# A change to a kernel

A Trainium2 kernel in raw Bass. Each change is traced through the code before it is run; then its result is given, and at the end why.

## The inputs

From the reference program:

~~~python
D_MODEL = 1024
BATCH = 1
SEQ = 256
DEPTH = 2
CHUNK = 64
N_MIXERS = 2
N_ATTN_LAYERS = (DEPTH + 1) // 2
N_REC_LAYERS = DEPTH // 2
N_HEADS = 16
HEAD_DIM = D_MODEL // N_HEADS
LEFT_CHUNKS = 8
BAND_CHUNKS = LEFT_CHUNKS + 1
BAND = BAND_CHUNKS * CHUNK
MAX_REL_DIST = 128
N_REL = 2 * MAX_REL_DIST + 1
NEG_INF = -1e30
D_RNN = D_MODEL
N_RG_BLOCKS = 8
RG_BLOCK = D_RNN // N_RG_BLOCKS
CONV_WIDTH = 4
RG_C = 8.0
D_FF = 4 * D_MODEL
RMS_EPS = 1e-6
N_A = DEPTH // 2
N_B = DEPTH - N_A
PLE_DIM = 256
RWKV_HEAD = 64
RWKV_HEADS = D_MODEL // RWKV_HEAD
DECAY_LORA = 64
ICLR_LORA = 64
GN_EPS = 64e-5
DIFF_HEAD = 64
DIFF_HEADS = D_MODEL // (2 * DIFF_HEAD)
ROPE_DIMS = DIFF_HEAD // 4
ROPE_THETA = 500000.0
Q_BLOCK = 128
NORM_EPS = 1e-6
SUBLN_EPS = 1e-5
_drawn_inputs = setup_inputs
def setup_inputs(seed=0):
    out = dict(first_inputs(seed))
    for name, value in second_inputs(seed + 1).items():
        if name != "x":
            out[name + "_2"] = value
    return out
def setup_inputs(seed=0):
    import zlib
    import numpy as np
    out = dict(_drawn_inputs(seed))
    spreads = {}
    factors = {'rec_b_ga': 8.0,
     'rec_b_gx': 8.0,
     'norm_post_2': 3.445,
     'a_lnx_g_2': 4.387,
     'a_lnx_b_2': 3.594,
     'kv_norm_2': 4.99,
     'b_subln_2': 6.981,
     'ple_norm_2': 3.707}
    for name, (base, spread) in spreads.items():
        noise = np.random.default_rng([zlib.crc32(name.encode()), seed]).standard_normal(out[name].shape)
        drawn = base * np.exp(spread * noise) if base else spread * noise
        out[name] = jnp.asarray(drawn.astype(out[name].dtype))
    for name, factor in factors.items():
        out[name] = (out[name] * factor).astype(out[name].dtype)
    return out
~~~

## The kernel

This version passes the check below. Parts that the changes do not touch are left out, as marked.

~~~python
from contextlib import ExitStack
import numpy as np
import concourse.bass as bass
from concourse import mybir
ALU = mybir.AluOpType
ACT = mybir.ActivationFunctionType
F32 = mybir.dt.float32
F32R = mybir.dt.float32r
AX = mybir.AxisListType
P = 128
SEQ, D = 256, 1024
NT, KT = SEQ // P, D // P
# ... lines 13 to 19 left out
REC = ["x0", "x1", "x2", "x3", "x4", "x5", "g0", "x6", "x7", "g1", "y0", "y1", "g2", "g3", "y2", "y3", "y4", "y5", "y6", "y7"]
# ... lines 21 to 27 left out
for _m in range(4 * W_TILES):
    SPLITS.append(SPLITS[-1] + (_m not in PLAIN_PIECES))
# ... lines 30 to 67 left out
def build(nc, x, w, cols, rows, consts, relt, lora1, lora2, pT, lam, out):
    with ExitStack() as ctx:
# ... lines 70 to 84 left out
        psum = ctx.enter_context(nc.psum_tensor("psum", [P, 8, HALF], F32))
# ... lines 86 to 117 left out
        S = 2048
# ... lines 119 to 139 left out
        for _i in range(T_H8 + 1):
            for _b in range(4):
                bank_ = 4 + _b if _i in SPLIT_T or _i == T_N5 else 3 if _i in (T_K, T_QB) else 6 + _b % 2
                BANK_OF.append(bank_)
                PREVIOUS.append(_last.get(bank_))
                _last[bank_] = len(BANK_OF) - 1
                ACT_BANKS.append(ACT_BANKS[-1] + (_i in SPLIT_T or _b % 2 == 0))
                DVE_BANKS.append(DVE_BANKS[-1] + (_i in SPLIT_T or _b % 2 == 1))
# ... lines 148 to 152 left out
        def hold_clock(bank, n, square=None):
# ... lines 154 to 272 left out
        state_filled, state_ready, ys_filled, y_sq, y_var, y_root, y_ready, bv_ready, y_cent = (
            sem(n) for n in ("state_filled", "state_ready", "ys_filled", "y_sq", "y_var", "y_root", "y_ready",
                             "bv_ready", "y_cent"))
# ... lines 276 to 340 left out
        def pe_piece_of_tile(pe, n, i, bank, lhs, t):
            m = 4 * n + i
            tt = slice(t * P, (t + 1) * P)
            for j in range(2):
                k = 2 * i + j
                pairs = parts([x_[:, k, tt] for x_ in lhs], (high(m, 2, HALF)[:, j, :], low(m, 2, HALF)[:, j, :]))
                for q, (a, b) in enumerate(pairs):
                    ins = nc.tensor.matmul(psum[:, bank + t, :], a, b, start=(k == 0 and q == 0), stop=(k == KT - 1 and q == 2))
            return ins
        def pe_chunk(pe, n, c, lhs, banks_free, ready=None):
            for i in range(4):
                piece_ready(pe, 4 * n + i)
                if ready is not None:
                    ready(i)
                if i == 0 and banks_free is not None:
                    banks_free(pe, c)
                pe_piece(pe, n, i, 2 * (c % 2), lhs)
        def pe_linear(pe, first, chunks, lhs, banks_free=None, ready=None):
            for c in range(chunks):
                pe_chunk(pe, first + c, c, lhs, banks_free, ready if c == 0 else None)
        def pe_feature_tile(pe, m, out, ready=None):
            piece_ready(pe, m)
            for k in range(KT):
                if ready is not None and k % 2 == 0:
                    ready(k // 2)
                for q, (a, b) in enumerate(parts((high(m, KT, P)[:, k, :], low(m, KT, P)[:, k, :]), [x_[:, k, :] for x_ in xT2])):
                    ins = nc.tensor.matmul(out, a, b, start=(k == 0 and q == 0), stop=(k == KT - 1 and q == 2))
            ins.then_inc(piece_used, 1)
        xn = view(0, NT, D)
        xb = view(2 * S, KT, SEQ + 3)
        yg, xc, rg, ig, aa, th, bb_, hs = (view(i * S, KT, SEQ) for i in (4, 5, 6, 7, 8, 9, 0, 1))
        og = xc
        sp8, nsp8, cb = little(KT), little(KT), little(KT)
        spt = [little(KT) for _ in range(5)]
        half_ga, half_gx = little(KT), little(KT)
        vN, kap, bet, kN = (view(i * S, NT, D) for i in (0, 1, 2, 3))
        Pd, Pi, Pp, aN, rN = (view(i * S, NT, D) for i in (4, 5, 6, 7, 8))
        gN, tmp1, tmp2, sg = view(S, NT, D), view(0, NT, D), view(10 * S, NT, D), view(11 * S, NT, D)
        yN = rN
        KR = view(4 * S, KT, 2, SEQ)
        bT, khT = view(6 * S, KT, SEQ), view(7 * S, KT, SEQ)
        xTs = view(XT, KT, SEQ + 1)
        dT = view(14 * S, KT, SEQ)
        xm = [view(13 * S, KT, SEQ), view(12 * S, KT, SEQ)]
        xn5 = view(4 * S, NT, D)
        lora2_sb = view(8 * S, 2, D)
        lora1_sb = view(9 * S, 2, KT, 64)
        lt = view(10 * S, 2, SEQ)
        WORK = 23040
        MN = view(10 * S, KT, 5, 64)
        M_OF, N_OF = {1: 3, 2: 0}, {0: 1, 1: 4, 2: 2}
        GR = 8
        U = [view(WORK + 4096 * b, GR, 5, HD) for b in range(2)]
        OFF = [view(WORK + 4096 * b + 2560, 2, GR, HD) for b in range(2)]
        WU = [view(WORK + 4096 * b + 2560, GR, P) for b in range(2)]
        XX = [view(WORK + 4096 * b + 3584, GR, HD) for b in range(2)]
        HF = KT // 2
        Sg = [[None] + [view(at + 256 * g, HF, 64) for g in range(3)] for at in (WORK + 8192, WORK)]
        stmp = [view(at + 768, HF, 64) for at in (WORK + 8192, WORK)]
        STATE_BANK, YS_BANKS = [3, 4], [(3, 7), (5, 6)]
        xg = view(9 * S, KT, SEQ)
        bonus_v = row[:, 0:2, :]
        bon = little(32).rearrange("p (t h) -> p t h", t=NT)
        pc = little(32).rearrange("p (f g) -> p f g", f=KT)
        nrm = [[little(16).rearrange("p (t h) -> p t h", t=NT) for _ in range(2)] for _ in range(2)]
        mu_y, vr_y, rt_y, rs_y = (little(32).rearrange("p (t h) -> p t h", t=NT) for _ in range(4))
        ge = view(5 * S, NT, D)
        pss = [little(4).rearrange("p (c t) -> p c t", c=2) for _ in range(4)]
        posted = view(6 * S, NT, D)
        pT_sb = view(7 * S, 2, SEQ)
        MIXES = ["k", "w", "a", "r", "g", "v"]
        MU = {"r": 0, "k": 1, "v": 2, "g": 3, "w": 4, "a": 5}
        mixture = {"k": xm[0], "w": view(4 * S, KT, SEQ), "a": view(5 * S, KT, SEQ), "v": xm[0], "r": xm[1], "g": xg}
        hg = view(7 * S, NT, D)
        tss = [little(4).rearrange("p (c t) -> p c t", c=2) for _ in range(3)]
        def of_tile(a, i, n, t):
            return a[:, 2 * i:2 * i + 2 * n].rearrange("p (i t) -> p i t", t=NT)[:, :, t]
        def part_added(m, t, c):
            return (h_ready, 2 * m + 2) if (t, c) == (1, 1) else (h_tile0, 3 * m + 2 * t + c + 1)
        DVE_AT = {s_: i for i, s_ in enumerate(["x0", "x1", 1, 2, 3, 4, 5, 6, 7, 8, 9, 10, 11])}
# ... lines 421 to 430 stand in the diff
            eng.wait_ge(sems[b], pp * len(table) + table[step] + 1)
        kD, vD, qD, gD = (view(i * S, NT, D) for i in (0, 1, 2, 3))
        kDT, qDT, oD, oD2 = view(4 * S, KT, SEQ), view(5 * S, KT, SEQ), view(6 * S, NT, D), view(7 * S, NT, D)
        rt = [view(8 * S + 128 * i, NT, 8, 8) for i in range(4)]
        sd = view(9 * S, 4, 384)
        pt2 = view(8 * S + 1024, 2, 384)
        lamb = view(9 * S + 1536, 4, 64)
        lamp = view(9 * S + 1792, 2, 64)
        lams, lame, nlam = little(2), little(2), little(1)
        KVQG = [(kD, 0), (qD, 0), (vD, 0), (kD, 1), (qD, 1), (vD, 1), (gD, 0), (gD, 1)]
        KVQG_BANK = [0, 2, 0, 2, 0, 0, 0, 0]
        KVQG_X = [xTb2, xT2, xTb2, xTb2, xT2, xTb2, xT2, xT2]
        FILL2 = [2, 1, 1, 2, 2, 2, 1, 1, 1, 1, 1, 1, 1, 1, 1, 1]
        FILLED2 = [sum(FILL2[:hh]) for hh in range(HEADS + 1)]
        TILE_AT2 = {2: 3, 4: 4, 7: 5, 11: 6, 15: 7}
        PAIR_AT2 = {5: (0, 0, 2), 6: (1, 0, 3), 7: (2, 1, 2), 8: (3, 1, 3)}
        PV_AT2 = {2 * g + 5 + (g >= 4): g for g in range(8)}
        LAM0 = 0.8 - 0.6 * float(np.exp(-0.3))
        rd = [little(4).rearrange("p (c t) -> p c t", c=2) for _ in range(2)]
        def mlp_order():
            yield 1, 0
            for c in range(1, 8):
                yield 1, c
                yield 2, c - 1
            yield 2, 7
        def w1_piece(m, c, f):
            return 4 * ((W_MLP0, W_MLP1)[m] + list(mlp_order()).index((1, c))) + f
        def w2_piece(m, c, f):
            return 4 * ((W_MLP0, W_MLP1)[m] + list(mlp_order()).index((2, c))) + f
        def project_act(act, c):
            dst, half = QKV[c]
            used(act, W_QKV + c)
            nc.scalar.activation(dst[:, 0, half * HALF:(half + 1) * HALF], psum[:, QKV_BANK[c], :], ACT.Copy,
                                 scale=rstd[:, 0:1]).then_inc(qkv_act, 1)
        def project_dve(dve, c):
            dst, half = QKV[c]
            used(dve, W_QKV + c)
            nc.vector.tensor_scalar(dst[:, 1, half * HALF:(half + 1) * HALF], psum[:, QKV_BANK[c] + 1, :],
                                    rstd[:, 1:2], None, ALU.mult).then_inc(qkv_dve, 1)
        def attention_act(act, split_until):
            for hh in range(HEADS + 1):
                split_until(4 * W_QKV + 12 + FILLED[min(hh, 8)] + (7 if hh < 8 else 8))
                if hh < HEADS:
                    act.wait_ge(mx_ready, hh + 1)
                    buf = sbuf_s[:, hh % 3, :]
                    nc.scalar.activation(buf[:, 0:256], buf[:, 0:256], ACT.Exp, bias=nmx[:, hh, 1:2],
                                         accum_out=sums[:, hh, 1:2])
                    nc.scalar.activation(buf[:, 256:384], buf[:, 256:384], ACT.Exp, bias=nmx[:, hh, 0:1],
                                         accum_out=sums[:, hh, 0:1]).then_inc(exp_done, 1)
                if hh + 1 in PAIR_AT and PAIR_AT[hh + 1][0] % 2 == 0:
                    i, which, b = PAIR_AT[hh + 1]
                    evacuate_pair(act, T_K, i, (qT, kT)[which], b)
                if hh + 1 in TILE_AT:
                    project_act(act, TILE_AT[hh + 1])
                if hh >= 1:
                    g = hh - 1
                    act.wait_ge(pt_filled, g + 1)
                    if g >= 2:
                        act.wait_ge(pv_done, g - 1)
                    nc.scalar.copy(sbuf_pt[:, g % 2, :], psum[:, 6 + g % 2, 0:384]).then_inc(pt_copied, 1)
        def mlp_act(act, m, split_until):
            for c in range(8):
                for b in range(2):
                    split_until(w1_piece(m, c, 2 * b + 1) + 1 + AHEAD)
                    used_piece(act, w1_piece(m, c, 2 * b + 1))
                    if c >= 1:
                        act.wait_ge(z_low, 16 * m + 2 * (c - 1) + b + 1)
                    u = slice(2 * b, 2 * b + 2)
                    nc.scalar.activation(zr[:, u, :], psum[:, 4 + 2 * (c % 2) + b, :], ACT.Relu).then_inc(z_relu, 1)
                    act.wait_ge(z_relu, 16 * m + 2 * c + b + 1)
                    if c >= 2:
                        used_piece(act, w2_piece(m, c - 2, 3))
                    nc.scalar.activation(zh[:, c % 2, u, :], zr[:, u, :], ACT.Square).then_inc(z_high, 1)
            split_until(min(w2_piece(m, 7, 0) + RING, 4 * W_RKVG))
        def head_outputs(dve, settle, g):
            dve.wait_ge(exp_done, 4 * g + 4)
            settle(nc.vector.reciprocal(rsum[:, 4 * g:4 * g + 4, :], sums[:, 4 * g:4 * g + 4, :]))
            dve.wait_ge(pv_done, 4 * g + 4)
            dst = on[:, :, 4 * g * HD:(4 * g + 4) * HD].rearrange("p t (h d) -> p h t d", d=HD)
            src = psum[:, O_BANK[g], :].rearrange("p (h t d) -> p h t d", t=NT, d=HD)
# ... lines 511 to 599 left out
        def _(pool):
# ... lines 601 to 655 left out
            for pp in range(GROUPS):
                for b in range(2):
                    core_wait(pool, core_dve, DVE_AT, pp, b, "x1")
                    nc.gpsimd.tensor_tensor(U[b][:, :, 0, :], U[b][:, :, 1, :], C("eye2").unsqueeze(1).broadcast_to([P, GR, HD]),
                                            ALU.add).then_inc(core_pool[b], 1)
                if pp == 0:
# ... lines 662 to 684 left out
            def rope(i):
# ... lines 686 to 689 left out
                x1, x2 = v[:, :, :, 0:8], v[:, :, :, 8:16]
                for d, s0, s1 in ((0, x1, cosb), (1, x2, sinb), (2, x2, cosb), (3, x1, sinb)):
                    ins = nc.gpsimd.tensor_tensor(rt[d], s0, s1, ALU.mult)
                pool_settle(ins)
                nc.gpsimd.tensor_tensor(x1, rt[0], rt[1], ALU.subtract)
# ... lines 695 to 719 left out
        def _(act):
# ... lines 721 to 806 left out
            split_until(REC_AT["x0"] + RING)
# ... lines 808 to 919 left out
            for pp in range(GROUPS):
                for s_, b in ORDER:
                    if s_ not in ACT_AT:
                        continue
                    if pp == 1 and s_ == 11 and b == 0:
                        y_square(0)
                        y_deviation(0)
                    f0, B = 4 * pp + 2 * b, 4 * b
                    core_wait(act, core_filled, PE_AT, pp, b, s_)
                    eight = lambda k: psum[:, B + k, :].rearrange("p (q n) -> p q n", q=GR)
                    if s_ == 2:
                        act.wait_ge(core_pool[b], pp + 1)
# ... lines 932 to 949 left out
                    if pp == 1 and b == 1 and s_ in (2, 4, 6, 8):
# ... lines 951 to 1094 left out
        def _(dve):
# ... lines 1096 to 1398 left out
            for pp in range(GROUPS):
                for s_, b in ORDER:
                    f0, B = 4 * pp + 2 * b, 4 * b
                    if pp == 1 and b == 1 and s_ == 1:
                        first_state(0)
                    if pp == 1 and b == 0:
# ... lines 1405 to 1411 left out
                    core_wait(dve, core_filled, PE_AT, pp, b, s_)
# ... lines 1413 to 1429 left out
                    elif s_ == 3:
                        dve.wait_ge(core_pool[b], pp + 1)
# ... lines 1432 to 1608 left out
        def _(pe):
# ... lines 1610 to 1804 left out
            def state_step(half, g):
                pe.wait_ge(state_ready, 3 * half + g)
                for f in range(HF):
                    for p0 in (0, HD):
                        n = 256 * (g - 1) + 64 * f
                        ins = nc.tensor.matmul(psum[p0:p0 + HD, STATE_BANK[half], n:n + 64], MN[p0:p0 + HD, half * HF + f, M_OF[g], :],
                                               Sg[half][g][p0:p0 + HD, f, :], start=True, stop=True)
                ins.then_inc(state_filled, 1)
# ... lines 1813 to 1824 left out
            for pp in range(GROUPS):
                for s_, b in ORDER:
                    f0, B = 4 * pp + 2 * b, 4 * b
                    dve_did = lambda st, p_=pp: core_wait(pe, core_dve, DVE_AT, p_, b, st)
                    act_did = lambda st, p_=pp: core_wait(pe, core_act, ACT_AT, p_, b, st)
# ... lines 1830 to 1846 left out
                    if isinstance(s_, str):
                        fi = int(s_[1])
                        f = f0 + fi
                        if fi == 0 and pp > 0:
                            dve_did(11, pp - 1)
                            act_did(11, pp - 1)
                        for t in range(NT):
                            for k, left in enumerate((bT, khT)):
                                for hh, c in CORNERS:
                                    hr = here[hh]
                                    ins = nc.tensor.matmul(psum[here[c], B + 2 * hh + fi, 256 * t + P * k:256 * t + P * k + P],
                                                           left[hr, f, tok(t, c)], KR[hr, f, :, tok(t, c)], start=True, stop=True)
                    elif s_ == 1:
                        dve_did("x0")
                        for fi in range(2):
                            for t in range(NT):
                                for hh, c in CORNERS:
                                    n = HD * (2 * fi + t)
                                    ins = nc.tensor.matmul(psum[here[c], B + 2 * hh, n:n + HD], KR[here[hh], f0 + fi, 0, tok(t, c)],
                                                           bT[here[hh], f0 + fi, tok(t, c)], start=True, stop=True)
                    elif s_ == 2:
                        dve_did(1)
                        both(1, X_, U1)
                        both(2, U1, X_)
                        ins = both(3, lambda fi, hh, t, q, c: u[here[c], q, 3, :], V_)
                    elif s_ == 3:
                        dve_did(2)
                        act_did(2)
                        pe.wait_ge(core_pool[b], pp + 1)
                        both(0, X_, Z_)
                        both(1, X_, U1)
                        ins = both(2, U1, X_)
                    elif s_ == 4:
                        dve_did(3)
                        act_did(3)
                        both(3, X_, Z_)
                        ins = both(2, U1, X_)
                    elif s_ == 5:
                        dve_did(4)
                        act_did(4)
                        ins = both(0, X_, Z_)
                    elif s_ in (6, 8):
                        dve_did(s_ - 1)
                        both(1, Z_, lambda fi, hh, t, q, c: C("eye2")[here[c], :])
                        ins = both(2, lambda fi, hh, t, q, c: o_[here[c], (s_ - 6) // 2, q, :], Z_)
                    elif s_ in (7, 9):
                        dve_did(s_ - 1)
                        act_did(s_ - 1)
                        ins = both(0, X_, U1)
                    elif s_ == 10:
                        dve_did(9)
                        for fi, hh, t, q in many:
                            for w_, rhs in enumerate((lambda c: kap[here[c], t, head(fi, hh)], lambda c: u[here[c], q, 3, :])):
                                for c in range(2):
                                    n = P * (q % 4) + HD * w_
                                    ins = nc.tensor.matmul(psum[here[c], B + 1 + q // 4, n:n + HD], z_(q, c), rhs(c),
                                                           start=True, stop=True)
                    else:
                        act_did(10)
                        dve_did(10)
                        if pp == 1:
                            pe.wait_ge(ys_taken, 2)
                        for fi in range(2):
                            f = f0 + fi
                            for t in range(NT):
                                for c in range(2):
                                    g = 2 * t + c
                                    for hh in range(2):
                                        w_, hd = wu[here[c], slot(fi, hh, t), :], head(fi, hh)
                                        at = lambda n: psum[here[hh], B + 2 + c, (P if c else 192) * fi + 64 * (n - 3 * c):
                                                            (P if c else 192) * fi + 64 * (n - 3 * c) + 64]
                                        if g in (1, 2):
                                            o = at(M_OF[g])
                                            nc.tensor.matmul(o, C("eye2")[here[c], :], C("eye2")[here[c], :], start=True, stop=False)
                                            nc.tensor.matmul(o, w_[:, 0:64], bet[here[c], t, hd], start=False, stop=True)
                                        if g < 3:
                                            o = at(N_OF[g])
                                            nc.tensor.matmul(o, kN[here[c], t, hd], vN[here[c], t, hd], start=True, stop=False)
                                            nc.tensor.matmul(o, bet[here[c], t, hd], w_[:, 64:128], start=False, stop=True)
                                for hh, c in CORNERS:
                                    q = slot(fi, hh, t)
                                    n = (256 if c else 0) + P * fi + HD * t
                                    nc.tensor.matmul(psum[here[hh], B + 1 + 2 * c, n:n + HD], wu[here[c], q, 0:64], u[here[c], q, 2, :],
                                                     start=True, stop=True)
                                for hh in range(2):
                                    q = slot(fi, hh, t)
                                    for c in range(2):
                                        o = psum[here[c], B, 256 * t + HD * (2 * fi + hh):256 * t + HD * (2 * fi + hh) + HD]
# ... lines 1935 to 1943 stand in the diff
                core_wait(pe, core_act, ACT_AT, GROUPS - 1, b, 11)
            def gate_piece(j, i):
                if j == 0:
                    mixed("g")(i)
                piece_ready(pe, 4 * (W_RKVG + 6 + j) + i)
                if (j, i) != (0, 0):
                    pe.wait_ge(xg_low, i + 1)
                pe_piece(pe, W_RKVG + 6 + j, i, 2 * j, xTb2 if (j, i) != (0, 0) else xg)
            core_done(0)
            gate_piece(0, 0)
            core_done(1)
            state_step(1, 1)
            gate_piece(0, 1)
            state_step(1, 2)
            gate_piece(0, 2)
            state_outputs(1)
            for n in range(3, 7):
                gate_piece(n // 4, n % 4)
            pe.wait_ge(y_ready, 1)
            pe_transposes(pe, T_YA, yN, blocks=(0, 1))
            gate_piece(1, 3)
            def embed_pe(tile, e_n, T):
                pe.wait_ge(lor_landed, 48 + 16 * e_n)
                hold_clock(4, 3)
                pe.wait_ge(part_sq, 8 * e_n + 4)
                pe.wait_ge(part_gain, 4 * e_n + 4)
                for k in range(2):
                    m = 4 * tile + k
                    piece_ready(pe, m)
                    piece_ready(pe, m + 2)
                    for c in range(2):
                        for t in range(NT):
                            ins = nc.tensor.matmul(psum[:, 2 * c + t, :], pT_sb[:, k, t * P:(t + 1) * P],
                                                   raw(m)[:, c * HALF:(c + 1) * HALF], start=(k == 0), stop=(k == 1))
                    ins.then_inc(piece_used, 2 * k + 1)
                pe_transposes(pe, T, h, h_halves(pe, 6 + e_n))
                for i in range(4):
                    piece_ready(pe, 4 * (tile + 1) + i)
                    for t in range(NT):
                        bank_out(pe, 4 * T + max(i, t))
                        ins = pe_piece_of_tile(pe, tile + 1, i, 4, xT2, t)
                    ins.then_inc(piece_used, 1)
                for t in range(NT):
                    for i in range(4):
                        piece_ready(pe, 4 * (tile + 2) + i)
                        ins = pe_piece_of_tile(pe, tile + 2, i, 6, xT2, t)
                        if t == 1:
                            ins.then_inc(piece_used, 1)
                    if t == 0:
                        ins.then_inc(gate_pass, 1)
            def out_piece(first, T, i):
                piece_ready(pe, 4 * first + i)
                transposed(pe, T)(i)
                pe_piece(pe, first, i, 0, xT2)
            out_piece(W_OUT_A, T_YA, 0)
            pe.wait_ge(y_ready, 2)
            pe_transposes(pe, T_YA, yN, blocks=(2, 3))
            for i in (1, 2, 3):
                out_piece(W_OUT_A, T_YA, i)
            pe_chunk(pe, W_OUT_A + 1, 1, xT2, None)
            embed_pe(W_PLE0, 0, T_H6)
            def token_ready(t):
                def ready(b):
                    pe.wait_ge(h_token, 2 * t + b // 2 + 1)
                    if t == 0:
                        pe.wait_ge(gate_act, max(1, b))
                return ready
            pe.wait_ge(ge_ready, 1)
            hold_clock(0, 8)
            pe_transposes_of_tile(pe, T_H7, h, 0, token_ready(0))
            hold_clock(0, 14)
            pe_transposes_of_tile(pe, T_H7, h, 1, token_ready(1))
            def kvqg_out(n):
                pe.wait_ge(kv_act, n)
                pe.wait_ge(kv_dve, min(n, 6))
            def kvqg_piece(c, i):
                piece_ready(pe, 4 * (W_KVQG + c) + i)
                pe_piece(pe, W_KVQG + c, i, KVQG_BANK[c], KVQG_X[c])
            for c in range(2):
                for i in range(4):
# ... lines 2024 to 2096 left out
def layout(inp):
    f = lambda n: np.ascontiguousarray(np.asarray(inp[n]))
    tiles = []
    def cols_tile(wm, c):
        tiles.append(wm[:, c * HALF:(c + 1) * HALF].reshape(KT, P, HALF).transpose(1, 0, 2).reshape(P, 4096))
    def rows_tile(wm, c):
        tiles.append(wm[c * HALF:(c + 1) * HALF].reshape(4, P, D).transpose(1, 0, 2).reshape(P, 4096))
    def feature_tiles(wm, c):
        tiles.append(wm[:, c * HALF:(c + 1) * HALF].reshape(KT, P, 4, P).transpose(1, 2, 0, 3).reshape(P, 4096))
# ... lines 2106 to 2112 left out
    def ple(i):
        half = f("ple_w_2")[i].reshape(2, P, D).transpose(1, 0, 2).reshape(P, 2048)
        tiles.append(np.concatenate([half, half], 1))
# ... lines 2116 to 2130 left out
    both = np.stack([gates, gates], 1).transpose(4, 0, 1, 2, 3, 5).reshape(P, 4096)
    rec |= {f"g{i}": both[:, i * PIECE:(i + 1) * PIECE] for i in range(4)}
    for n in range(5):
        tiles.append(np.concatenate([rec[name] for name in REC[4 * n:4 * n + 4]], 1))
# ... lines 2135 to 2186 left out
~~~

## The check

Each version is built for the chip and then run in the instruction-level simulator with its race detector on. The run must end, and the outputs must be finite and agree with the reference within bounds. A version can fail by a data race, a semaphore race, a deadlock, NaN or inf, wrong values, a read of memory that it has not written, or a refusal by the build. The simulator fills memory that was never written with NaN and refuses most reads of bytes that still belong to an earlier tile.

## Change 1, to the kernel above

~~~diff
--- before.py
+++ after.py
@@ -421,10 +421,8 @@
         ACT_AT = {s_: i for i, s_ in enumerate([2, 3, 4, 6, 8, 10, 11])}
         PE_AT = {s_: i for i, s_ in enumerate(["x0", "x1"] + list(range(1, 12)))}
         GROUPS = 2
-        ORDER = [("x0", 0), ("x1", 0), (1, 0), ("x0", 1), ("x1", 1)]
-        for _s in range(2, 12):
-            ORDER += [(_s, 0), (_s - 1, 1)]
-        ORDER.append((11, 1))
+        ORDER = [(_s, _b) for _b in range(2) for _s in ("x0", "x1", 1)]
+        ORDER += [(_s, _b) for _s in range(2, 12) for _b in range(2)]
         def slot(fi, hh, t):
             return 4 * hh + 2 * fi + t
         def core_wait(eng, sems, table, pp, b, step):
@@ -1935,9 +1933,9 @@
                                         nc.tensor.matmul(o, u[here[c], q, 4, :], vN[here[c], t, head(fi, hh)], start=True, stop=False)
                                         ins = nc.tensor.matmul(o, u[here[c], q, 2, :], wu[here[c], q, 64:128], start=False, stop=True)
                     ins.then_inc(core_filled[b], 1)
-                    if pp == 1 and b == 1 and s_ in (4, 5):
-                        state_step(0, s_ - 3)
-                    if pp == 1 and b == 1 and s_ == 6:
+                    if pp == 1 and b == 1 and s_ in (5, 6):
+                        state_step(0, s_ - 4)
+                    if pp == 1 and b == 1 and s_ == 7:
                         state_outputs(0)
             def core_done(b):
                 core_wait(pe, core_dve, DVE_AT, GROUPS - 1, b, 11)
~~~

### Trace

1. Hunks, in order.
 - `ORDER` is rebuilt. It sets the step order of the ACT, DVE and PE loops, and so the use of `core_filled[b]`, `core_dve`, `core_act`, banks 0-3 (b=0) and 4-7 (b=1), `U`, `OFF`, `WU` and `XX`.
 - On PE, `state_step(0, 1)` and `state_step(0, 2)` move from after (4,1) and (5,1) to after (5,1) and (6,1). `state_outputs(0)` moves from after (6,1) to after (7,1). These touch `state_ready`, `state_filled`, bank 3 and `YS_BANKS[0]` = (3, 7).

2. Orders expanded.
 - Old: x0/0, x1/0, 1/0, x0/1, x1/1, 2/0, 1/1, 3/0, 2/1, ..., 11/0, 10/1, 11/1.
 - New: x0/0, x1/0, 1/0, x0/1, x1/1, 1/1, 2/0, 2/1, 3/0, ..., 10/1, 11/0, 11/1.
 - Both have 26 entries. Each adjacent pair (s,0),(s-1,1) is swapped. Within each b the sequence is still x0, x1, 1..11.

3. Do semaphore targets still fit? `core_wait` waits for `pp * len(table) + table[step] + 1` on `sems[b]`. These counts depend only on the order within one b. DVE (4,1) at pp=1 is 13+5+1 = 19 under either order. The targets hold.

4. Can the three queues cross? PE step s waits only on DVE/ACT steps before s of the same b, e.g. `dve_did(s_ - 1)`. DVE and ACT step s waits on PE step s. All three walk the same list, so every producer stands earlier on its own queue. Pool waits for DVE x1 of each b and feeds `core_pool[b]`, used at ACT 2, DVE 3 and PE 3. Both x1 entries still precede (2,0). No cycle comes from the list alone.

5. New adjacency x1/1, 1/1 on PE: step 1 writes banks B and B+2, that is 4 and 6. x0 wrote the same banks through `B + 2 * hh + fi` with fi=0. `dve_did("x0")` precedes the rewrite, and x1 uses 5 and 7. With b=0 this adjacency already existed at banks 0 and 2.

6. Does `state_step(0, g)` hit live data in bank 3? For b=0, bank 3 carries x1, then `both(3, ...)` at steps 2 and 4, then step 11. The `both` body is left out; its first argument agrees with ACT's `B + k`. PE (5,0) waits `dve_did(4)` and `act_did(4)`, and the new place after (5,1) follows (5,0). The next writer of bank 3 is (11,0), guarded by `pe.wait_ge(ys_taken, 2)`. Bank 3 is clear throughout.

7. `state_outputs(0)` adds bank 7. For b=1 its last core use before 11 is step 4, whose readers are awaited at (5,1). After (7,1) is later still, and (11,1) follows the `ys_taken` wait. No collision appears.

8. Is `first_state(0)` too early? It is called at pp=1, (1,1), formerly after DVE (2,0), now before it. It uses the pp=0 half of `MN`. Its body is left out. By then DVE has passed x0/0 and x0/1 of pp=1, whose `core_filled` follows PE's `dve_did(11, pp - 1)` and `act_did(11, pp - 1)` for both b. So step 11 of pp=0 has completed on both engines before it. Ordered, transitively.

9. Could moved state work deadlock DVE? The `if pp == 1 and b == 0:` block is partly left out; it stands before that step's `core_wait`.
 - Relative to b=0 the PE places are unchanged: state 1 between (5,0) and (6,0), state 2 between (6,0) and (7,0), outputs between (7,0) and (8,0).
 - For a DVE wait before (5,0) on state 1, PE (5,1) needs DVE (4,1), which now stands earlier. Before (6,0) on state 2, PE (6,1) needs DVE (5,1), earlier too. Before (7,0) on outputs, PE (7,1) needs DVE and ACT (6,1), earlier too. None closes a cycle.

10. ACT's hook for b=1 at steps 2, 4, 6, 8 is left out. State 1 after (5,1) needs ACT (4,1), whose core increment should precede a trailing hook; nothing printed makes that a cycle.

11. ACT `y_square(0)` and `y_deviation(0)` before (11,0) now follow ACT (10,1). That step needs PE (10,1), hence DVE (9,1), which precedes (10,0) and (11,0) on DVE. A DVE wait on `y_sq` at either place is met.

12. Buffers: `U[1]` to `XX[1]` end at WORK+8192, where `Sg[0]` starts. `Sg[1]` lies over b=0's area; its writer is unseen, and PE's use of half 1 still follows both `core_done` calls.

13. Weighing: no fault is found. The riskiest access is the state matmuls into bank 3 amid pp=1, closed by the step-4 waits at PE (5,0) and by `ys_taken` at (11,0). The PSUM page of the Trainium skill makes a same-bank overlap of two engines an error; these waits order it. The forecast is a pass, with the left-out hooks as the remaining doubt.

Verdict before the run: it passes the check (chance of passing: 86 in 100).

### Result

The version passed the check. It also gave the right result on a Trainium2 chip.

## Why change 1 passed

A near version failed with a data race:

~~~text
PsumBankConflict: PSUM bank conflict (core 0): PE WRITE(psum) and the earlier DVE READ(psum) both use PSUM bank 3, partitions 0-31, and nothing orders them: the earlier instruction is DVE instruction #448 and engine PE is only synchronized with DVE instructions through #447.
Prior Instruction I-3954 : DVE TensorTensor wait:S[core_filled0]>=19 out=[dt.float32@arena_set+23040:[[32800, 128], [320, 8], [1, 64]]] in=[dt.float32@psum_set+1536:[[4096, 128], [1, 512]], dt.float32@arena_set+23040:[[32800, 128], [320, 8], [1, 64]]] op=AluOpType.add  update:S[core_dve0]++1
[cut]
~~~

From that version to this one:

~~~diff
--- before.py
+++ after.py
@@ -1934,7 +1934,7 @@
                                         ins = nc.tensor.matmul(o, u[here[c], q, 2, :], wu[here[c], q, 64:128], start=False, stop=True)
                     ins.then_inc(core_filled[b], 1)
-                    if pp == 1 and b == 1 and s_ in (4, 5):
-                        state_step(0, s_ - 3)
-                    if pp == 1 and b == 1 and s_ == 6:
+                    if pp == 1 and b == 1 and s_ in (5, 6):
+                        state_step(0, s_ - 4)
+                    if pp == 1 and b == 1 and s_ == 7:
                         state_outputs(0)
             def core_done(b):
~~~

The weak place is bank 3, `STATE_BANK[0]`: at pp=1 the group b=0 still uses it through step 4. PE writes it for b=0 with `both(3, X_, Z_)` in step 4, and DVE then reads it.

The message's DVE #448 waits for `core_filled0` at 19 = 13 + 5 + 1, which is step 4 of b=0. Its input starts at element 1536 = 3 × 512, bank 3.

PE learns of that read's end at (5,0), through `dve_did(4)`. The old `ORDER` ran 4/0, 3/1, 5/0, 4/1, so `state_step(0, 1)` after (4,1) already stood behind that wait. The new one runs 4/0, 4/1, 5/0. The near version kept `s_ in (4, 5)`, so the state matmul came before (5,0). PE had then waited for DVE only as far as (3,1), likely #447.

With `s_ in (5, 6)` it follows (5,1), hence (5,0) and its wait.

The message as printed names only the DVE instruction. The PE side is `state_step(0, 1)`: of the places that differ between the two versions, only that one stood before (5,0) in the near version. The deciding rule comes from the message and from the PSUM page of the Trainium skill: two engines on one bank and quadrant must be ordered. The near version on a chip: not run.

The trace in hindsight. Step 6 decided it: "the new place after (5,1) follows (5,0)", whose `dve_did(4)` covers the very read in the near version's message. Its counts hold: 13 + 5 + 1 = 19 in step 3, 26 entries in step 2.

Step 4 is false in "waits only on DVE/ACT steps": PE step 3 also has `pe.wait_ge(core_pool[b], pp + 1)`, and step 11 at pp=1 has `pe.wait_ge(ys_taken, 2)`. Step 4 itself goes on to the Pool wait, and step 6 cites the other. Step 6's "The next writer of bank 3 is (11,0)" holds only of the core steps: `state_step(0, 2)` writes bank 3 before it, and `YS_BANKS[0]` is (3, 7).

Steps 8, 9, 10 and 12 rested on left-out lines: the body of `first_state`, the DVE block for b=0, the ACT hook, and the writer of `Sg[1]`. The pass settles these doubts for this version.

To carry over. When a step order shared by several engines is rebuilt, find for each extra matmul hung on a step the wait that frees its PSUM bank, and check that this wait still stands before it on PE in the new order.
